# A change to a kernel

A Trainium2 kernel in Tile. Each change is traced through the code before it is run; then its result is given, and at the end why.

## The inputs

From the reference program:

~~~python
D_MODEL = 1024
BATCH = 1
SEQ = 512
DEPTH = 1
HEAD_DIM = 64
ROPE_DIM = HEAD_DIM // 4
ROPE_THETA = 500000.0
Q_BLOCK = 128
A_HEADS = 8
A_KV_RANK = 256
A_TOPK_MAX = 256
IDX_HEADS = 8
IDX_DIM = 32
IDX_ROPE = IDX_DIM // 4
B_PATTERNS = ((128, 1), (512, 4), (2048, 16))
B_HEADS_PER_GROUP = 4
B_HEADS = B_HEADS_PER_GROUP * len(B_PATTERNS)
N_EXPERTS = 64
TOP_K = 8
N_GROUPS = 8
TOPK_GROUPS = 4
D_EXPERT = 256
D_SHARED = 256
ROUTED_SCALE = 2.5
MOE_BLOCK = 128
ALPHA = (2.0 * DEPTH) ** 0.25
BETA = (8.0 * DEPTH) ** -0.25
LN_EPS = 1e-5
RMS_EPS = 1e-6
IN_SIZES = (A_HEADS * HEAD_DIM, A_KV_RANK, ROPE_DIM, IDX_HEADS * IDX_DIM, IDX_DIM, IDX_HEADS,
            B_HEADS * HEAD_DIM, B_HEADS * HEAD_DIM, B_HEADS * HEAD_DIM, D_MODEL, D_MODEL)
IN_TOTAL = sum(IN_SIZES)
V_COL_BLOCK = 8
kernel_name = 'hybrid_dsa_dilated_moe_deepnorm'
~~~

The reference program's inputs, by name, type and shape:

~~~text
x: float32 [1, 512, 1024]
positions: int32 [1, 512]
w_in: float32 [1, 1024, 5432]
b_gate: float32 [1, 2048]
g_kv: float32 [1, 256]
w_uk: float32 [1, 256, 8, 48]
w_uv: float32 [1, 256, 8, 64]
w_branch_a: float32 [1, 512, 1024]
w_branch_b: float32 [1, 256, 1024]
w_o: float32 [1, 1024, 1024]
ln1_g: float32 [1, 1024]
ln1_b: float32 [1, 1024]
w_router: float32 [1, 1024, 64]
router_bias: float32 [1, 64]
w1_e: float32 [1, 64, 1024, 256]
w3_e: float32 [1, 64, 1024, 256]
w2_e: float32 [1, 64, 256, 1024]
ws1: float32 [1, 1024, 256]
ws3: float32 [1, 1024, 256]
ws2: float32 [1, 256, 1024]
ln2_g: float32 [1, 1024]
ln2_b: float32 [1, 1024]
~~~

## The kernel

This version passes the check below. Parts that the changes do not touch are left out, as marked.

~~~python
import math
from contextlib import ExitStack
import numpy as np
import concourse.bass as bass
import concourse.tile as tile
from concourse import mybir
F32 = mybir.dt.float32
F32R = mybir.dt.float32r
BF16 = mybir.dt.bfloat16
I32 = mybir.dt.int32
AF = mybir.ActivationFunctionType
OP = mybir.AluOpType
AX = mybir.AxisListType
PSUM = bass.MemoryType.PSUM
DRAM = bass.MemoryType.DRAM
S, D = 512, 1024
NE = 64
N_STAT = 4
N_SOLO = 2
N_TILE = N_STAT + N_SOLO + (NE - N_STAT - N_SOLO) // 2
ALPHA = 2.0 ** 0.25
NEG = -1.0e30
FILL = -3.0e38
REPL = -3.4e38
MAGIC = 12582912.0
TWO_PI = 6.283185307179586
# ... lines 27 to 29 left out
PI_LIM = 3.1415925
_C = {}
# ... lines 32 to 36 left out
NCST = _n
NCST1 = _C["ident"][0]
def const_pack():
# ... lines 40 to 42 left out
    def put(k, v):
        c[:, _C[k][0]:_C[k][1]] = v
# ... lines 45 to 62 left out
    put("rq", np.where((np.arange(128) // 64)[None, :] == (np.arange(128) // 64)[:, None], np.tile(rq, 2)[None], -7.0))
# ... lines 64 to 73 left out
    def kp(w):
        k = w.shape[0] // 128
        return np.ascontiguousarray(w.reshape(k, 128, -1).transpose(1, 0, 2))
# ... lines 77 to 115 left out
def hybrid_layer_kernel(tc, xT, xn, pos, w_idx, w_blk, w_uk, w_uv, w_ab, w_o, w_r, w_s13, w_s2, w_e, ln, b_gate,
# ... lines 117 to 119 left out
    V, A, T, G = nc.vector, nc.scalar, nc.tensor, nc.gpsimd
    mm = T.matmul
    cpool = es.enter_context(tc.tile_pool(name="cpool", bufs=1))
    pages = es.enter_context(tc.tile_pool(name="pages", bufs=16))
    spp = es.enter_context(tc.tile_pool(name="spp", bufs=3))
    xtp = es.enter_context(tc.tile_pool(name="xtp", bufs=2))
    w4 = es.enter_context(tc.tile_pool(name="w4", bufs=2))
    w2 = es.enter_context(tc.tile_pool(name="w2", bufs=7))
    sm = es.enter_context(tc.tile_pool(name="sm", bufs=2))
    ppj = es.enter_context(tc.tile_pool(name="ppj", bufs=4, space=PSUM))
    pss = es.enter_context(tc.tile_pool(name="pss", bufs=2, space=PSUM))
    pst = es.enter_context(tc.tile_pool(name="pst", bufs=1, space=PSUM))
    pso = es.enter_context(tc.tile_pool(name="pso", bufs=1, space=PSUM))
    dpool = es.enter_context(tc.tile_pool(name="dpool", bufs=1, space=DRAM))
    def page(shape, dt=F32, name="pg"):
        return pages.tile([128] + shape, dt, name=name, tag="g")
    def page_x(shape, dt=F32, name="px"):
        return xtp.tile([128] + shape, dt, name=name, tag="x")
    def t4(shape, dt=F32, name="t4"):
        return w4.tile([128] + shape, dt, name=name, tag="a")
    def t2(shape, dt=F32, name="t2"):
        return w2.tile([128] + shape, dt, name=name, tag="a")
    def small(shape, name, dt=F32, bufs=2):
        return sm.tile([128] + shape, dt, name=name, tag=name, bufs=bufs)
    def pj(name="pj"):
        return ppj.tile([128, 512], F32, name=name, tag="pj")
    def ps_s(name="ps_s"):
        return pss.tile([128, 512], F32, name=name, tag="s")
    def ps_t(dt=F32, n=512, name="ps_t"):
        return pst.tile([128, n], dt, name=name, tag="t")
    def ps_o(name="ps_o"):
        return pso.tile([128, 512], F32, name=name, tag="o")
    def weave(a, na, b, nb):
        acc = 0.0
        for _ in a:
            acc += nb / na
            while acc >= 1.0:
                acc -= 1.0
                next(b, None)
    def drain(g):
        for _ in g:
            pass
    xh = [page([4, 512], F32R, name=f"xh{i}") for i in range(2)]
    xl = [page([4, 512], F32R, name=f"xl{i}") for i in range(2)]
    def split_to(hi, lo, raw, eng=None):
        A.copy(hi, raw)
        (eng or V).tensor_tensor(lo, raw, hi, op=OP.subtract)
# ... lines 167 to 169 left out
    def load_x(i):
        xr = page([4, 512], name="xr")
        for q in range(4):
            nc.sync.dma_start(xr[:, q], xT[:, 4 * i + q])
            split_to(xh[i][:, q], xl[i][:, q], xr[:, q])
            yield
    c_all = cpool.tile([128, NCST - NCST1], F32, name="c_all")
# ... lines 177 to 179 left out
    tok_b = cpool.tile([128, 4, 2], BF16, name="tok_b")
    pos_i = cpool.tile([128, 8], I32, name="pos_i")
    bgh = cpool.tile([128, 16], F32, name="bgh")
    gkv = cpool.tile([128, 2], F32, name="gkv")
    rb = cpool.tile([128, NE], F32, name="rb")
    def C(k):
        a, b = _C[k]
        return c_t1[:, a:b] if b <= NCST1 else c_all[:, a - NCST1:b - NCST1]
    ident = C("ident")
    identr = cpool.tile([128, 128], F32R, name="identr")
    identb = cpool.tile([128, 128], BF16, name="identb")
    ut_b = cpool.tile([128, 128], BF16, name="ut_b")
    ones_b = cpool.tile([128, 128], BF16, name="ones_b")
# ... lines 193 to 204 left out
        V.tensor_scalar(bgh, bgh, 0.5, None, op0=OP.mult)
    sp_tags = [("sp", 3)]
    def work_tile(shape, dt, name):
        tag, bufs = sp_tags[0]
        sp_tags.append(sp_tags.pop(0))
        return spp.tile([128] + shape, dt, name=name, tag=tag, bufs=bufs)
    def parts(sp, a):
        return [sp[:, i].rearrange("p (a b) -> p a b", a=a) for i in range(2)]
    def split(raw, n, name="sp", eng=None, own=False):
        sp = page([2, n], F32R, name=name) if own else work_tile([2, n], F32R, name)
        hi, lo = parts(sp, raw.shape[1])
        split_to(hi, lo, raw, eng)
        return hi, lo
    feed, fed, ready = [], [0, 0, 0], []
    SPLITS, LOADS = 2, 4
# ... lines 220 to 222 left out
            def load(k=k, n=n, raw=[]):
                if not raw:
                    for _ in range(n if xload is not None else 0):
                        next(xload, None)
                    raw.append(page([n, N], name="raw"))
                    nc.sync.dma_start(raw[0], src[:, k:k + n])
                return raw[0]
# ... lines 230 to 251 left out
    def sub():
        if subs:
            lo, raw, hi = subs.pop(0)
            V.tensor_tensor(lo, raw, hi, op=OP.subtract)
    def x_nat(part, kt, c):
        return part[kt // 4][:, kt % 4, c * 128:(c + 1) * 128]
    def x_perm(part, kt, c):
        return part[kt // 4][:, kt % 4, c::4]
    def mm3(o_, ah, al, bh, bl, start, stop):
        mm(o_, lhsT=ah, rhs=bh, start=start, stop=False)
        mm(o_, lhsT=ah, rhs=bl, start=False, stop=False)
        mm(o_, lhsT=al, rhs=bh, start=False, stop=stop)
    late = []
    def flush():
        if late:
            next(late.pop(0), None)
# ... lines 268 to 290 left out
    def proj_tok(N, xsel, done):
        def prod(p_, kt, hi, lo, c):
            mm3(p_, xsel(xh, kt, c), xsel(xl, kt, c), hi, lo, kt == 0, kt == 7)
        return block(N, prod, done)
    cs = cpool.tile([128, 2, 8, 8], F32, name="cs")
    csi = cpool.tile([128, 2, 4, 4], F32, name="csi")
# ... lines 297 to 311 left out
        V.tensor_tensor(ang, ang, kk, op=OP.add)
# ... lines 313 to 315 left out
    def rope(q, H, nf, cos, sin):
        x = q.rearrange("p h (a f) -> p h a f", a=2)
        sh = [128, H, 2, nf]
        n = H * 2 * nf
        tmp = t2([2, n], name="rope")
        ta, tb = [tmp[:, i].rearrange("p (h a f) -> p h a f", h=H, a=2) for i in range(2)]
        V.tensor_tensor(ta, x, cos.unsqueeze(1).unsqueeze(1).broadcast_to(sh), op=OP.mult)
        V.tensor_tensor(tb, x, sin.unsqueeze(1).unsqueeze(1).broadcast_to(sh), op=OP.mult)
        V.tensor_tensor(x[:, :, 0], ta[:, :, 0], tb[:, :, 1], op=OP.subtract)
        V.tensor_tensor(x[:, :, 1], ta[:, :, 1], tb[:, :, 0], op=OP.add)
    def rsqrt(v, n, name):
        i_ = small([n], name + "_i", I32)
        V.tensor_single_scalar(i_, v.bitcast(I32), 1, op=OP.arith_shift_right)
        V.tensor_scalar(i_, i_, -1.0, float(0x5f3759df), op0=OP.mult, op1=OP.add)
        r_ = i_.bitcast(F32)
        q_ = small([n], name + "_q")
        for it in range(3):
# ... lines 333 to 338 left out
        return r_
    def rsqrt1(v, name):
        i_ = small([1], name + "_i", I32)
        V.tensor_single_scalar(i_, v.bitcast(I32), 1, op=OP.arith_shift_right)
        V.tensor_scalar(i_, i_, -1.0, float(0x5f3759df), op0=OP.mult, op1=OP.add)
        r_ = i_.bitcast(F32)
        vh = small([1], name + "_v")
        V.tensor_scalar(vh, v, -0.5, None, op0=OP.mult)
        for it in range(3):
            q_ = small([1], name + f"_q{it}")
            V.scalar_tensor_tensor(q_, r_, vh, r_, op0=OP.mult, op1=OP.mult)
            n_ = small([1], name + f"_n{it}")
            V.scalar_tensor_tensor(n_, q_, 1.5, r_, op0=OP.add, op1=OP.mult)
            r_ = n_
        return r_
    iqT = [page_x([4, 512], F32R, name=f"iqT{i}") for i in range(2)]
    iw_sb = cpool.tile([128, 4, 8], F32, name="iw_sb")
    ixs = {}
    def idx_done(c, ps):
        ix = t2([312], name="ix")
        A.copy(ix, ps[:, :312])
        ixs[c] = ix
    def idx_post():
        for c in range(4):
# ... lines 363 to 381 left out
            for h2 in range(2):
                pt = ps_t(F32R) if h2 else pso.tile([128, 512], F32R, name="ps_o", tag="o")
# ... lines 384 to 388 left out
            pt = pso.tile([128, 512], F32R, name="ps_o", tag="o")
# ... lines 390 to 415 left out
    def topk():
        for c in (1, 2, 3):
            acc = selb[c]
            for _ in range(16):
                m8 = small([8], "m8")
                V.max(out=m8, in_=acc)
                V.match_replace(out=acc, in_to_replace=m8, in_values=acc, imm_value=REPL)
                yield
            V.tensor_scalar(acc, acc, -3.2e38, NEG, op0=OP.is_gt, op1=OP.mult)
            chosen.add(c)
# ... lines 426 to 429 left out
    def ckv_done(c, ps):
        A.copy(ckr[:, c], ps[:, 0:256])
        A.copy(bv0[:, c], ps[:, 256:512])
        junk = t2([256], name="junk")
        V.tensor_tensor_reduce(out=junk, in0=ckr[:, c], in1=ckr[:, c], scale=1.0, scalar=0.0, op0=OP.mult,
                               op1=OP.add, accum_out=ssq[:, c:c + 1])
# ... lines 436 to 441 left out
        for _ in range(7):
# ... lines 443 to 451 left out
        def f(c, ps):
            qt = t2([8, 64], name="qt")
            A.copy(qt.rearrange("p h d -> p (h d)"), ps)
            yield
            rope(qt[:, :, 0:16], 8, 8, cs[:, 0, off + c], cs[:, 1, off + c])
            yield
            pt = ps_t()
            for j in range(4):
                T.transpose(pt[:, j * 128:(j + 1) * 128], qt[:, 2 * j:2 * j + 2].rearrange("p h d -> p (h d)"),
                            ident)
            A.copy(dst[:, :, c * 128:(c + 1) * 128], pt.rearrange("p (j q) -> p j q", j=4))
            yield
# ... lines 464 to 466 left out
    def uk_pieces():
        def load(uraw=[]):
            if not uraw:
                uraw.append(page([2, 2, 512], name="uraw"))
                nc.sync.dma_start(uraw[0][:, 0], w_uk)
                nc.sync.dma_start(uraw[0][:, 1], w_uv)
            return uraw[0]
        feed.extend((load, i, 1024, 0) for i in range(2))
    def ukuv():
        _, uh, ul = take()
# ... lines 477 to 484 left out
        _, uh, ul = take()
# ... lines 486 to 495 left out
    def gates(b):
        g_ = page([4, 512], name="gt")
        gt.append(g_)
        def prod(p_, kt, hi, lo, q):
            qs = slice(q * 128, (q + 1) * 128)
            mm3(p_, hi[:, qs], lo[:, qs], xh[kt // 4][:, kt % 4], xl[kt // 4][:, kt % 4], kt == 0, kt == 7)
        def done(q, p_):
            d = 2 * b + q % 2 + (8 if q >= 2 else 0)
            A.activation(g_[:, q], p_, AF.Tanh, scale=0.5, bias=bgh[:, d:d + 1])
        return block(512, prod, done)
    def along(b, n=1):
        for _ in range(n):
            next(b, None)
    def softmax_rows(ps, n, bias, mx, den, aw):
        nms = []
        for hh in range(2):
            V.tensor_tensor_reduce(out=aw[:, hh, :n], in0=ps[hh][:, :n], in1=bias, scale=1.0, scalar=-3.4e38, op0=OP.add,
                                   op1=OP.max, accum_out=mx[hh])
            nms.append(small([1], "nm", bufs=4))
            V.tensor_scalar(nms[hh], mx[hh], -0.125, None, op0=OP.mult)
        for hh in range(2):
            A.activation(aw[:, hh, :n], aw[:, hh, :n], AF.Exp, scale=0.125, bias=nms[hh], accum_out=den[hh])
# ... lines 518 to 534 left out
    def rows_of(aw, hh, n):
        return aw[:, 2, hh * n:(hh + 1) * n] if n <= 256 else aw[:, 2 + hh, :n]
    def att_tile():
        return spp.tile([128, 4, 512], F32, name="aw", tag="aw", bufs=2)
# ... lines 539 to 553 left out
    HALF = [slice(0, 64), slice(64, 128)]
    aoT = [None, None]
    def sparse_jobs():
        aoT[:] = [page([4, 512], F32R, name=f"aoT{i}") for i in range(2)]
        po = {}
        def job(c, j):
# ... lines 560 to 571 left out
            for hh in range(2):
                L = aw[:, hh, :n]
# ... lines 574 to 590 left out
    st0 = cpool.tile([128, 4, 2, 4], F32, name="st0")
    st1 = cpool.tile([128, 4, 2, 4], F32, name="st1")
    stn = cpool.tile([128, 4, 2, 4], F32, name="stn")
    boT = [None]
    ods = []
    def dilated_jobs(grp):
# ... lines 597 to 601 left out
        def job(c, j):
# ... lines 603 to 636 left out
            if j == 1:
                A.copy(od[:, grp, :, cc], po[c][:, :256].rearrange("p (j q) -> p j q", j=2))
        return [job(c, j) for c in range(4) for j in range(2)]
    def dilated_join():
        od = ods[0]
        std = dpool.tile([S, 8], F32, name="std")
        nc.sync.dma_start(std.rearrange("(i r) f -> i r f", r=4), st1.rearrange("p r a h -> p r (a h)"))
        nc.sync.dma_start(stn.rearrange("p c a h -> p c (a h)"), std.rearrange("(c p) f -> p c f", p=128))
        mj = small([4, 4], "mj", bufs=1)
        V.tensor_tensor(mj, st0[:, :, 0], stn[:, :, 0], op=OP.max)
        wgt = small([2, 4, 4], "wgt", bufs=1)
        V.tensor_tensor(wgt[:, 0], st0[:, :, 0], mj, op=OP.subtract)
        V.tensor_tensor(wgt[:, 1], stn[:, :, 0], mj, op=OP.subtract)
        A.activation(wgt, wgt, AF.Exp, scale=0.125)
        dj = small([2, 4, 4], "dj", bufs=1)
        V.tensor_tensor(dj[:, 0], wgt[:, 0], st0[:, :, 1], op=OP.mult)
# ... lines 653 to 658 left out
        for j in range(2):
            pw = []
            for g in range(2):
                p_ = ps_s()
                for c in range(4):
                    wx = t2([2, 64], name="wx")
                    V.tensor_copy(wx, wgt[:, g, c, 2 * j:2 * j + 2].unsqueeze(2).broadcast_to([128, 2, 64]))
                    T.transpose(p_[:, c * 128:(c + 1) * 128], wx.rearrange("p a b -> p (a b)"), ident)
                pw.append(p_)
            bo = t2([512], name="bo")
            V.tensor_tensor(bo, od[:, 0, j], pw[0], op=OP.mult)
            bo1 = t2([512], name="bo1")
            V.tensor_tensor(bo1.rearrange("p (i r) -> p i r", r=4), od[:, 1, j].rearrange("p (r i) -> p i r", r=4),
                            pw[1].rearrange("p (i r) -> p i r", r=4), op=OP.mult)
# ... lines 673 to 676 left out
    def ab_load(b):
        raw = page([6, 256], name="rab")
        nc.sync.dma_start(raw, w_ab[b])
        lo_ = t4([2, 512], F32R, name="spb")
        hb, lb = [lo_[:, i].rearrange("p (a b) -> p a b", a=2) for i in range(2)]
        ha = split(raw[:, 0:4], 1024, "spa")
        split_to(hb, lb, raw[:, 4:6])
        return ha, (hb, lb)
    def branches(b, sab):
        g_ = gt[b]
        hl = sab[b]
        for d in range(2):
            ds_ = slice(d * 128, (d + 1) * 128)
            pa, pb = ps_s(), (ps_t() if d == 0 else ps_o())
            for k in range(4):
                mm3(pa, hl[0][0][:, k, ds_], hl[0][1][:, k, ds_], aoT[0][:, k], aoT[1][:, k], k == 0, k == 3)
            yield
            for k in range(2):
                mm3(pb, hl[1][0][:, k, ds_], hl[1][1][:, k, ds_], boT[0][:, 0, k], boT[0][:, 1, k], k == 0, k == 1)
            if d == 0 and b < 3:
                sab.append(ab_load(b + 1))
            ga, gb = g_[:, d], g_[:, 2 + d]
            V.scalar_tensor_tensor(ga, ga, 1.0, pa, op0=OP.add, op1=OP.mult)
# ... lines 700 to 702 left out
            for t in range(2):
                tt = slice(256 * t, 256 * t + 256)
                A.activation(mh[t][:, kd], ga[:, tt], AF.Copy, scale=0.5)
                V.scalar_tensor_tensor(ml[t][:, kd], ga[:, tt], 0.5, mh[t][:, kd], op0=OP.mult, op1=OP.subtract)
            yield
    def expert_load(q, eid=None, eng=()):
        src = w_e[q:q + 1] if eid is None else w_e[bass.ds(nc.sync.value_load(eid[0:1, bass.ds(q, 1)], min_val=0,
                                                                             max_val=NE - 1), 1)]
        r = []
        for i in range(3):
            t_ = page([2048], name="we")
            (G if i in eng else nc.sync).dma_start(t_, src[:, :, i * 2048:(i + 1) * 2048].rearrange("a p f -> p (a f)"))
            r.append(t_)
        return r
    def xl_all():
        yield from load_x(0)
        yield from load_x(1)
        load_consts()
        yield
        rope_tables()
    xld = xl_all()
    pieces(w_idx, 312, (1, 1, 2, 2, 2), xld)
    for j in (0, 5, None, 1, 2, 3, 4, 6, 7, 8, 9):
        if j is None:
            uk_pieces()
        else:
            pieces(w_blk[j], 512)
    with tc.manual_schedule(engines={mybir.EngineType.SP}):
        drain(proj_tok(312, x_nat, idx_done))
        drain(xld)
    def fill():
        yield from proj_tok(512, x_nat, ckv_done)
# ... lines 735 to 743 left out
        bv12 = dst["bv12"] = page([4, 512], name="bv12")
        yield from proj_tok(512, x_perm, lambda c, ps: A.copy(bv12[:, c], ps))
        for b in range(4):
            yield from gates(b)
    with tc.manual_schedule(engines={mybir.EngineType.PE, mybir.EngineType.DVE}):
        f_ = fill()
        ip, cn, sc_, tk = idx_post(), ckv_norm(), scores(), topk()
        for n in range(16):
            next(f_)
            if n >= 4:
                along(ip)
        drain(ip)
        for n in range(16):
            next(f_)
            along(cn)
            if n >= 1:
                along(sc_)
        drain(cn)
        for n in range(34):
            next(f_)
            along(sc_)
            if n == 10:
                drain(sc_)
            if n > 10:
                along(tk)
        bursts(dilated_jobs(0), f_, lambda job: 2, tk)
        sj = sparse_jobs()
        bursts(sj, f_, lambda job: 3 if job in sj[12:] else 2, tk)
    with tc.manual_schedule(engines={mybir.EngineType.PE}):
        bursts(dilated_jobs(1), f_, lambda job: 2)
        dj_ = dilated_join()
        next(dj_)
        for _ in range(12):
            next(f_, None)
        for _ in range(2):
            next(dj_)
            for _ in range(2):
                next(f_, None)
        mh[:] = [page([8, 256], F32R, name=f"mh{i}") for i in range(2)]
        ml[:] = [page([8, 256], F32R, name=f"ml{i}") for i in range(2)]
        sab = [ab_load(0)]
        drain(f_)
        sp_tags[:] = [("sp", 3), ("aw", 2), ("sp", 3), ("aw", 2), ("sp", 3)]
        for b in range(4):
            drain(branches(b, sab))
    def ln_bcast(i, name, eng=None):
        t_ = page([2, D], name=name)
        (eng or nc.scalar).dma_start(t_, bass.AP(tensor=ln.tensor, offset=ln.offset + 2 * i * D, ap=[[0, 128], [1, 2 * D]]))
        return t_
    def layer_norm(z, gb, o_, name):
        bs = small([2, 6], name + "_bs")
        for i in range(2):
            V.bn_stats(bs[:, i], z[:, i * 512:(i + 1) * 512])
        mv = small([2], name + "_mv")
        V.bn_aggr(mv, bs)
        ve = small([1], name + "_ve")
        V.tensor_scalar(ve, mv[:, 1:2], 1e-5, None, op0=OP.add)
        r_ = rsqrt1(ve, name)
        V.scalar_tensor_tensor(z, z, mv[:, 0:1], gb[:, 0], op0=OP.subtract, op1=OP.mult)
        V.scalar_tensor_tensor(o_, z, r_, gb[:, 1], op0=OP.mult, op1=OP.add)
    wts = {}
    ln1 = ln_bcast(0, "ln1")
    h_sb = [page_x([2, D], name=f"h{i}") for i in range(2)]
    hT = []
    s13, s2 = [], []
    wr_sb = t2([8, NE], name="wr_sb")
    nc.scalar.dma_start(wr_sb, w_r)
    pos1 = cpool.tile([128, 4, N_TILE], F32, name="pos1")
    pos0 = cpool.tile([128, 4, N_STAT], F32, name="pos0")
    hD = dpool.tile([S, D], F32, name="hD")
    accD = dpool.tile([S, D], F32, name="accD")
    HQ = 1
    HV = 1
    YG = 0
    hz = [h_sb[1 - c // 2][:, c % 2] for c in range(4)]
    OST = (1,2,5,8)
    GA = 2
    FL = (4,2,1,5,0,2,1)
    wo_sp = []
    def wo_pieces():
        for half in range(2):
            for k in (0, 4):
                raw = page([4, 512], name="raw")
                nc.sync.dma_start(raw, w_o[half][:, k:k + 4])
                for j in (0, 2):
                    yield half, k + j, split(raw[:, j:j + 2], 1024, "wo", own=len(wo_sp) >= 5)
    def wo_tile(c):
        ct = slice(c % 2 * 128, c % 2 * 128 + 128)
        ps = [pj() for _ in range(2)]
        src = wo_pieces() if c == 0 else iter(wo_sp)
        for half, k, (hi, lo) in src:
            if c == 0:
                wo_sp.append((half, k, (hi, lo)))
            if k == 0:
                hs = slice(half * 512, (half + 1) * 512)
                xt_ = t2([512], name="xt_")
                nc.scalar.dma_start(xt_, xn[:, c, hs])
            for r in range(2):
# ... lines 842 to 847 left out
    xsel = cpool.tile([128, 4, 4, NE], BF16, name="xsel")
    def route(c):
        cc = slice(c * 128, (c + 1) * 128)
        pl = ps_s()
        for kt in range(8):
            mm(pl[:, :NE], lhsT=hT[c // 2][:, c % 2, kt], rhs=wr_sb[:, kt], start=(kt == 0), stop=(kt == 7))
        yield
        rt = t2([4, NE], name="rt")
        s_, bi, wr_ = rt[:, 0], rt[:, 1], rt[:, 2]
        A.activation(s_, pl[:, :NE], AF.Tanh, scale=0.5)
        V.tensor_scalar(s_, s_, 0.5, 0.5, op0=OP.mult, op1=OP.add)
        V.tensor_tensor(bi, s_, rb, op=OP.add)
# ... lines 860 to 866 left out
        V.max(out=top, in_=gs)
        V.memset(top[:, 4:8], -REPL)
        rk = small([8], "rk")
        V.match_replace(out=rk, in_to_replace=top, in_values=gs, imm_value=REPL)
        V.tensor_scalar(rk, rk, -3.2e38, NEG, op0=OP.is_gt, op1=OP.mult)
        V.tensor_tensor(bg, bg, rk.unsqueeze(2).broadcast_to([128, 8, 8]), op=OP.add)
        e8 = small([8], "e8")
        V.max(out=e8, in_=bi)
        V.match_replace(out=bi, in_to_replace=e8, in_values=bi, imm_value=REPL)
# ... lines 876 to 879 left out
        V.tensor_reduce(ws, s_, axis=AX.X, op=OP.add)
        V.reciprocal(ws, ws)
        V.tensor_scalar(s_, s_, ws, 2.5, op0=OP.mult, op1=OP.mult)
        V.tensor_copy(xsel[:, c, 1], s_)
        V.tensor_tensor(wr_, s_, xsel[:, c, 1], op=OP.subtract)
        V.tensor_copy(xsel[:, c, 2], wr_)
        V.tensor_tensor(wr_, wr_, xsel[:, c, 2], op=OP.subtract)
        V.tensor_copy(xsel[:, c, 3], wr_)
    def h_rows(c):
        layer_norm(hz[c], ln1, hz[c], "ln1")
        (nc.scalar if HQ else nc.sync).dma_start(hD[c * 128:(c + 1) * 128], hz[c])
        yield
        if c % 2 == 0:
            hT.append(page([2, 8, 128], name=f"hT{c // 2}"))
        for q in range(2):
            pt = ps_t() if q == 0 else ps_o()
            for k in range(4):
                kk_ = 4 * q + k
                T.transpose(pt[:, k * 128:(k + 1) * 128], hz[c][:, kk_ * 128:(kk_ + 1) * 128], ident)
            dst_ = hT[c // 2][:, c % 2, 4 * q:4 * q + 4].rearrange("p k t -> p (k t)")
            if q and c == 3 and HV:
                V.tensor_copy(dst_, pt)
            else:
                A.copy(dst_, pt)
        yield
        ro = route(c)
        yield next(ro)
        ya = t4([D], name="ya")
        if YG:
            G.tensor_scalar(ya, hz[c], ALPHA, None, op0=OP.mult)
        else:
            A.activation(ya, hz[c], AF.Copy, scale=ALPHA)
        nc.scalar.dma_start(accD[c * 128:(c + 1) * 128], ya)
        yield from ro
    def places(dst_, selx, n):
        pp = ps_o()
        for c in range(4):
            for c2 in range(c + 1):
                mm(pp[:, c * n:(c + 1) * n], lhsT=(ut_b if c2 == c else ones_b), rhs=selx[:, c2], start=(c2 == 0),
                   stop=(c2 == c))
        V.tensor_tensor(dst_, pp[:, :4 * n].rearrange("p (c e) -> p c e", c=4), selx, op=OP.mult)
    tws = cpool.tile([128, 4, N_STAT, 3], BF16, name="tws")
    def one_hot(pos_, i):
        oh = t2([4, 128], BF16, name="oh")
        V.tensor_tensor(oh, C("iota1").unsqueeze(1).broadcast_to([128, 4, 128]),
                        pos_[:, :, i].unsqueeze(2).broadcast_to([128, 4, 128]), op=OP.is_equal)
        return oh
    def slot_mm(oh, qs, tw_):
        pl = ps_o()
        if qs is None or tw_ is not None:
            for c in range(4):
                mm(pl[:, 0:2], lhsT=oh[:, c], rhs=tok_b[:, c], start=(c == 0), stop=(c == 3))
        if tw_ is not None:
            for c in range(4):
                mm(pl[:, 2:2 + 3 * len(qs)], lhsT=oh[:, c],
                   rhs=tw_[:, c, qs[0]:qs[0] + len(qs)].rearrange("p q a -> p (q a)"), start=(c == 0), stop=(c == 3))
        return pl
    def slot_rows(pl):
        lo_ = small([1], "li", bufs=4)
        V.tensor_scalar(lo_, pl[:, 1:2], 512.0, None, op0=OP.add)
        ii = small([1], "ii", I32, bufs=8)
        V.tensor_tensor(ii, pl[:, 0:1], lo_, op=OP.add)
        return ii
    def slot_weights(pl, n):
        wv = small([2], "wv", bufs=8)
        V.tensor_reduce(wv[:, :n], pl[:, 2:2 + 3 * n].rearrange("p (q a) -> p q a", a=3), axis=AX.X, op=OP.add)
        return wv
    def tile_list(oh, qs, tw_):
        pl = slot_mm(oh, qs, tw_)
        return [slot_rows(pl), slot_weights(pl, len(qs))]
    tiles = [[q] for q in range(N_STAT + N_SOLO)]
    tiles += [[q, q + 1] for q in range(N_STAT + N_SOLO, NE, 2)]
    lists = {}
    Pm = cpool.tile([128, 128], BF16, name="Pm")
    eid = cpool.tile([1, NE], I32, name="eid")
    tw = cpool.tile([128, 4, NE, 3], BF16, name="tw")
    selq = cpool.tile([128, 4, NE], BF16, name="selq")
    selt = cpool.tile([128, 4, N_TILE], BF16, name="selt")
    def order():
        seld = t2([4, 2, NE], BF16, name="seld")
        V.tensor_copy(seld, xsel[:, :, 0].unsqueeze(2).broadcast_to([128, 4, 2, NE]))
        pc = ps_o()
        for c in range(4):
            mm(pc[:, 0:NE], lhsT=ones_b, rhs=xsel[:, c, 0], start=(c == 0), stop=(c == 3))
        for c in range(4):
            mm(pc[:, NE:NE + 2], lhsT=seld[:, c].rearrange("p a e -> p (a e)"), rhs=ones_b[:, 0:2], start=(c == 0),
               stop=(c == 3))
        cn = small([NE + 2], "cn", bufs=1)
        A.copy(cn, pc[:, 0:NE + 2])
        V.memset(cn[:, 0:N_STAT], -1.0)
        own = cn[:, NE:NE + 1]
        b1 = small([NE], "b1", bufs=1)
        V.scalar_tensor_tensor(b1, cn[:, 0:NE], own, C("lte"), op0=OP.is_equal, op1=OP.mult)
        V.scalar_tensor_tensor(b1, cn[:, 0:NE], own, b1, op0=OP.is_gt, op1=OP.add)
        rk = small([1], "rke", bufs=1)
        V.tensor_reduce(rk, b1, axis=AX.X, op=OP.add)
        sc = C("stat")
        V.tensor_scalar(rk, rk, sc[:, 0:1], sc[:, 1:2], op0=OP.mult, op1=OP.add)
        V.tensor_scalar(Pm, C("rq"), rk, None, op0=OP.is_equal)
        ecol = small([1], "ecol", BF16, bufs=1)
        V.tensor_copy(ecol, sc[:, 2:3])
        yield
        pe = ps_o()
        mm(pe[0:1, 0:NE], lhsT=ecol[0:NE], rhs=Pm[0:NE, 0:NE], start=True, stop=True)
        V.tensor_copy(eid, pe[0:1, 0:NE])
        pt = ps_t(BF16, 1024)
        for c in range(4):
            for a in range(2):
                T.transpose(pt[:, (2 * c + a) * 128:(2 * c + a + 1) * 128],
                            xsel[:, c, 2 * a:2 * a + 2].rearrange("p a e -> p (a e)"), identb)
        xT_ = t2([1024], BF16, name="xselT")
        A.copy(xT_, pt)
        yield
        for a in range(2):
            pq = pj()
            for c in range(4):
                mm(pq[:, c * 128:(c + 1) * 128], lhsT=xT_[:, (2 * c + a) * 128:(2 * c + a + 1) * 128], rhs=Pm,
                   start=True, stop=True)
            pv = pq.rearrange("p (c b e) -> p c b e", c=4, b=2)
            if a == 0:
                A.copy(selq, pv[:, :, 0])
                V.tensor_copy(tw[:, :, :, 0], pv[:, :, 1])
            else:
                V.tensor_copy(tw[:, :, :, 1], pv[:, :, 0])
                A.copy(tw[:, :, :, 2], pv[:, :, 1])
        q0 = N_STAT + N_SOLO
        V.tensor_copy(selt[:, :, :q0], selq[:, :, :q0])
# ... lines 1007 to 1010 left out
    nbi = cpool.tile([1, NE + 1], I32, name="nbi")
    def spill():
        q0 = N_STAT + N_SOLO
        pc = ps_o()
        for c in range(4):
            mm(pc[0:1, 0:N_TILE], lhsT=ones_b[:, 0:1], rhs=selt[:, c], start=(c == 0), stop=(c == 3))
        nt = t2([3, N_TILE], name="nt")[0:1]
        for b in range(3):
            V.tensor_scalar(nt[:, b], pc[0:1, 0:N_TILE], 128.5 + 128.0 * b, None, op0=OP.is_gt)
# ... lines 1020 to 1023 left out
        V.tensor_copy(nbi[:, q0 + 1:NE:2], nt[:, 0, q0:])
        nm_ = t2([1], name="nmx")[0:1]
        V.tensor_reduce(nm_, nt[:, 0], axis=AX.X, op=OP.max)
        V.tensor_copy(nbi[:, NE:NE + 1], nm_)
    xgs, xts = {}, {}
    def gather_rows(ii, xg):
        G.indirect_dma_start(out=xg, out_offset=None, in_=hD[:, :],
                             in_offset=bass.IndirectOffsetOnAxis(ap=ii[:, 0:1], axis=0),
                             bounds_check=S - 1, oob_is_err=False)
        return xg
    def gather(i):
        xgs[i] = gather_rows(lists[i][0], xg2[i // 2 % (GA - 1)][:, i % 2])
    def xpose_to(xt, xg, q):
        pt = ps_t()
        for k in range(4):
            kk_ = 4 * q + k
            T.transpose(pt[:, k * 128:(k + 1) * 128], xg[:, kk_ * 128:(kk_ + 1) * 128], ident)
        split_to(xt[:, 0, 4 * q:4 * q + 4], xt[:, 1, 4 * q:4 * q + 4], pt.rearrange("p (k t) -> p k t", k=4))
    def xpose(i, q):
        if q == 0:
            xts[i] = page_x([2, 8, 128], F32R, name="xt")
        xpose_to(xts[i], xgs[i], q)
    def act_si(ph, w_):
        si = t2([256], name="si")
        A.activation(si, ph[:, 0:256], AF.Silu)
        V.scalar_tensor_tensor(si, si, w_, ph[:, 256:512], op0=OP.mult, op1=OP.mult)
        return si
    def act_t(si):
        pt = ps_o()
        for f in range(2):
            T.transpose(pt[:, f * 128:(f + 1) * 128], si[:, f * 128:(f + 1) * 128], ident)
        at = t2([2, 2, 128], F32R, name="at")
        split_to(at[:, 0], at[:, 1], pt[:, :256].rearrange("p (f t) -> p f t", f=2))
        return at
    def finish(ii, py, last=False):
        y = t4([D], name="y")
        for n in range(2):
            if n and last:
                V.tensor_copy(y[:, n * 512:(n + 1) * 512], py[n])
            else:
                A.copy(y[:, n * 512:(n + 1) * 512], py[n])
        G.indirect_dma_start(out=accD[:, :], out_offset=bass.IndirectOffsetOnAxis(ap=ii[:, 0:1], axis=0),
                             in_=y, in_offset=None, compute_op=OP.add, bounds_check=S - 1, oob_is_err=False)
    sh_si = {}
    def shared(c):
        cc = slice(c * 128, (c + 1) * 128)
        p_ = pj()
        for kt in range(8):
            mm(p_, lhsT=hT[c // 2][:, c % 2, kt], rhs=s13[kt // 4][:, kt % 4], start=(kt == 0), stop=(kt == 7))
            yield
        si = t2([256], name="si")
        A.activation(si, p_[:, :256], AF.Silu)
        V.tensor_tensor(si, si, p_[:, 256:], op=OP.mult)
        sh_si[c] = si
    def shared_out(c):
        pt = ps_o()
        for f in range(2):
            T.transpose(pt[:, f * 128:(f + 1) * 128], sh_si[c][:, f * 128:(f + 1) * 128], ident)
        at = t2([2, 128], name="ats")
        A.copy(at, pt[:, :256].rearrange("p (f t) -> p f t", f=2))
        yield
        y = t4([D], name="ys")
        for n in range(2):
            py = pj()
            for f in range(2):
                mm(py, lhsT=at[:, f], rhs=s2[0][:, f, n * 512:(n + 1) * 512], start=(f == 0), stop=(f == 1))
                yield
            A.copy(y[:, n * 512:(n + 1) * 512], py)
        G.dma_start(accD[c * 128:(c + 1) * 128], y, accum_op=OP.add)
    def shared_all():
        yield from shared(0)
        yield from shared(1)
        yield from shared_out(0)
        yield from shared(2)
        yield from shared_out(1)
        yield from shared(3)
        yield from shared_out(2)
        yield
        yield from shared_out(3)
    sh_rest = shared_all()
    def fill_sh(n):
        for _ in range(n):
            next(sh_rest, None)
    LOOK = 2
    SHE = 2
    OHP = 1
    AHEAD = 4
    def prefetch(q):
        if q < NE and q not in wts:
            wts[q] = expert_load(q, None if q < N_STAT else eid)
    WL = ((),(0,),(),(1,),())
    EG = (0,1,2)
    PL = 5
    tile_of = {q: i for i, tl in enumerate(tiles) for q in tl}
    steps = []
    TE = 0
    for q in range(NE + 1):
        if q == NE - 1 and TE:
            steps += [(q - 1, 4), (q - 1, 5)] + [(q, p_) for p_ in range(4)]
            continue
        for p_ in range(4):
            if q < NE:
                steps.append((q, p_))
            if q > 0 and p_ in (2, 3):
                steps.append((q - 1, 2 + p_))
    pieces, lpend = {}, []
    todo = iter(steps)
    def split_next(eng=None):
        st_ = next(todo, None)
        if st_ is None:
            return
        q, p_ = st_
        if p_ == 0 and eng is None:
            for j in range(q + AHEAD + 1):
                prefetch(j)
        wp = wts[q][p_ // 2].rearrange("p (k n) -> p k n", k=4)
        pieces[st_] = split(wp[:, 2 * (p_ % 2):2 * (p_ % 2) + 2], 1024, eng=eng)
    A.activation(small([1], "warm", bufs=1), ident[:, 0:1], AF.Silu)
    with tc.manual_schedule(engines={mybir.EngineType.PE, mybir.EngineType.SP, mybir.EngineType.Pool}):
        ch = [h_rows(c) for c in range(4)]
        for c in range(4):
            for n, _ in enumerate(wo_tile(c)):
                if c and n in (0, 7):
                    next(ch[c - 1], None)
                elif c > 1 and n in (1, 2, 3):
                    next(ch[c - 2], None)
            for j in WL[c]:
                wts[j] = expert_load(j)
            if c == 0:
                for i in range(2):
                    s13.append(page([4, 512], name=f"s13{i}"))
                    nc.sync.dma_start(s13[i], w_s13[:, 4 * i:4 * i + 4])
                s2.append(page([2, D], name="s2"))
                nc.sync.dma_start(s2[0], w_s2)
        for j in WL[4]:
            wts[j] = expert_load(j)
        xg2 = [page([2, D], name=f"xg{i}") for i in range(GA - 1)]
        for _ in range(PL):
            split_next(G)
        next(ch[3])
        fill_sh(4)
        drain(ch[2])
        for x_ in xg2:
            G.memset(x_, 0.0)
        for n in FL[:3]:
            fill_sh(n)
            next(ch[3])
        fill_sh(FL[3])
        places(pos0, xsel[:, :, 0, 0:N_STAT], N_STAT)
        ohs = [one_hot(pos0, 0)]
        fill_sh(FL[4])
        for i in range(2):
            if i:
                ohs.append(one_hot(pos0, 1))
            lists[i] = [slot_rows(slot_mm(ohs[i], None, None))]
            gather(i)
        if 2 not in wts:
            wts[2] = expert_load(2, None, EG)
        drain(ch[3])
        for j in range(3):
            V.tensor_copy(tws[:, :, :, j], xsel[:, :, 1 + j, 0:N_STAT])
        ohs.append(one_hot(pos0, 2))
        fill_sh(FL[5])
        lists[2] = tile_list(ohs[2], tiles[2], tws)
        xpose(0, 0)
        fill_sh(1)
        xpose(0, 1)
        gather(2)
        ohs.append(one_hot(pos0, 3))
        od_ = order()
        next(od_)
        lists[3] = tile_list(ohs[3], tiles[3], tws)
        fill_sh(FL[6])
    for q in range(AHEAD):
        prefetch(q)
    LG = (1,)
    dummies, ln2 = [], []
    phs, sis, ats, pys = {}, {}, {}, {}
    with tc.manual_schedule():
        for n, (q, p_) in enumerate(steps):
            i = tile_of[q]
            first, last = q == tiles[i][0], q == tiles[i][-1]
            if n in OST:
                next(od_, None)
            if n in (2, 3):
                lists[n - 2] += tile_list(ohs[n - 2], tiles[n - 2], tws)[1:]
            if lpend and p_ == 3:
                j, oh = lpend.pop()
                lists[j] = tile_list(oh, tiles[j], tw)
            if p_ == 0 and first and n and i + GA < len(tiles):
                gather(i + GA)
            j = i + GA + 1
            if first and p_ == 1 + OHP and N_STAT <= j < len(tiles):
                lpend.append((j, one_hot(pos1, j)))
            if n == max(OST) + 1:
                spill()
            if i and n % SHE == 0 and next(sh_rest, 1) == 1 and not ln2:
                ln2.append(ln_bcast(1, "ln2", nc.sync))
                for i_ in range(5):
                    dummies.append(page([2048], name=f"dum{i_}"))
                    nc.sync.dma_start(dummies[-1][:, :8], pos.bitcast(F32))
            if p_ == 4 and q == NE - 2 and TE:
                sis[q] = act_si(phs.pop(q), lists[i][1][:, q - tiles[i][0]:][:, 0:1])
                ats[q] = act_t(sis.pop(q))
            if p_ == 0 and q > 0 and q - 1 in phs:
                sis[q - 1] = act_si(phs.pop(q - 1), lists[tile_of[q - 1]][1][:, q - 1 - tiles[tile_of[q - 1]][0]:][:, 0:1])
            while len(pieces) <= LOOK and len(pieces) < len(steps) - n:
                split_next()
            hi, lo = pieces.pop((q, p_))
            if p_ < 4:
                if p_ == 0:
                    phs[q] = ps_s()
                for r in range(2):
                    k = 2 * p_ + r
                    mm3(phs[q], xts[i][:, 0, k], xts[i][:, 1, k], hi[:, r], lo[:, r], k == 0, k == 7)
            else:
                f = p_ - 4
                if first and f == 0:
                    pys[i] = [pj(), pj()]
                for n_ in range(2):
                    mm3(pys[i][n_], ats[q][:, 0, f], ats[q][:, 1, f], hi[:, n_], lo[:, n_], first and f == 0,
                        last and f == 1)
                if last and f == 1:
                    finish(lists[i][0], pys.pop(i), n == len(steps) - 1)
            if p_ == 1 and q - 1 in sis:
                ats[q - 1] = act_t(sis.pop(q - 1))
            if p_ == 1 and last and i + 1 < len(tiles):
                xpose(i + 1, 0)
            if p_ == 4 and q + 2 < NE and q + 1 == tiles[tile_of[q + 1]][-1]:
                xpose(tile_of[q + 1] + 1, 1)
            if q == 0 and p_ == 2:
                xpose(1, 1)
            if q == NE - 1 and p_ == 3:
                sis[q] = act_si(phs.pop(q), lists[i][1][:, q - tiles[i][0]:][:, 0:1])
                ats[q] = act_t(sis.pop(q))
            if n == len(steps) - 4:
                for d_ in dummies:
                    G.memset(d_[:, :8], 0.0)
    def overflow():
        q0 = N_STAT + N_SOLO
        with tc.If(nc.values_load(nbi[0:1, NE:NE + 1], min_val=0, max_val=3) > 0):
            posq = t2([4, NE], name="posq")
            V.tensor_copy(posq[:, :, :q0], pos1[:, :, :q0])
            V.tensor_copy(posq[:, :, q0::2], pos1[:, :, q0:])
            V.tensor_copy(posq[:, :, q0 + 1::2], pos1[:, :, q0:])
            with tc.For_i(0, NE, 1) as q:
                with tc.If(nc.values_load(nbi[0:1, bass.ds(q, 1)], min_val=0, max_val=3) > 0):
                    w_ = expert_load(q, eid)
                    pc, wc = t2([4, 1], name="pc"), t2([4, 1, 3], BF16, name="wc")
                    V.tensor_copy(pc, posq[:, :, bass.ds(q, 1)])
                    V.tensor_copy(wc, tw[:, :, bass.ds(q, 1)])
                    for b in range(1, 4):
                        pb = t2([4, 1], name="pb")
                        V.tensor_scalar(pb, pc, -128.0 * b, None, op0=OP.add)
                        ii, wv = tile_list(one_hot(pb, 0), [0], wc)
                        xg = page([D], name="xgo")
                        G.memset(xg, 0.0)
                        gather_rows(ii, xg)
                        xt = page_x([2, 8, 128], F32R, name="xt")
                        xpose_to(xt, xg, 0)
                        xpose_to(xt, xg, 1)
                        ph = ps_s()
                        for p_ in range(4):
                            hi, lo = split(w_[p_ // 2].rearrange("p (k n) -> p k n", k=4)[:, 2 * (p_ % 2):][:, :2], 1024)
                            for r in range(2):
                                k = 2 * p_ + r
                                mm3(ph, xt[:, 0, k], xt[:, 1, k], hi[:, r], lo[:, r], k == 0, k == 7)
                        at = act_t(act_si(ph, wv[:, 0:1]))
                        py = [pj(), pj()]
                        for f in range(2):
                            hi, lo = split(w_[2].rearrange("p (k n) -> p k n", k=4)[:, 2 * f:2 * f + 2], 1024)
                            for n_ in range(2):
                                mm3(py[n_], at[:, 0, f], at[:, 1, f], hi[:, n_], lo[:, n_], f == 0, f == 1)
                        finish(ii, py)
    overflow()
    zs = [page([D], name="z") for _ in range(4)]
    mv = small([4, 2], "mv2", bufs=1)
    for c in range(4):
        nc.sync.dma_start(zs[c], accD[c * 128:(c + 1) * 128])
    rs = []
    for c in range(4):
        bs = small([2, 6], "bs2", bufs=4)
        for i in range(2):
            V.bn_stats(bs[:, i], zs[c][:, i * 512:(i + 1) * 512])
        V.bn_aggr(mv[:, c], bs)
        V.scalar_tensor_tensor(zs[c], zs[c], mv[:, c, 0:1], ln2[0][:, 0], op0=OP.subtract, op1=OP.mult)
        ve = small([1], "ve2", bufs=4)
        V.tensor_scalar(ve, mv[:, c, 1:2], 1e-5, None, op0=OP.add)
        r_ = rsqrt1(ve, ("ln1", "ln2")[c % 2])
        if c in LG:
            A.activation(zs[c], zs[c], AF.Copy, scale=r_)
            G.tensor_tensor(zs[c], zs[c], ln2[0][:, 1], op=OP.add)
        else:
            V.scalar_tensor_tensor(zs[c], zs[c], r_, ln2[0][:, 1], op0=OP.mult, op1=OP.add)
        nc.sync.dma_start(out[c * 128:(c + 1) * 128], zs[c])
    es.close()
_ORDER = ["xT", "xn", "pos", "w_idx", "w_blk", "w_uk", "w_uv", "w_ab", "w_o", "w_r", "w_s13", "w_s2", "w_e", "ln",
          "b_gate", "g_kv", "rbias", "cst"]
def kernel(**inputs):
    import concourse.bacc as _bacc
    from concourse.bass_utils import run_bass_kernel_spmd as _run
    nc = _bacc.Bacc("TRN2", target_bir_lowering=False, num_devices=1, dynamic_dma_scratch_size=2048)
    packed = pack_inputs(inputs)
    arrays, args = {}, []
    for name in _ORDER:
        a = np.ascontiguousarray(packed[name])
        arrays[f"in_{name}_dram"] = a
        args.append(nc.dram_tensor(f"in_{name}_dram", a.shape, mybir.dt.from_np(a.dtype), kind="ExternalInput").ap())
    args.append(nc.dram_tensor("out_0_dram", (S, D), F32, kind="ExternalOutput").ap())
    with tile.TileContext(nc) as tc:
        hybrid_layer_kernel(tc, *args)
    r = _run(nc, [arrays], core_ids=[0])
    return r.results[0]["out_0_dram"].reshape(1, S, D)
~~~

## The check

Each version is built for the chip and then run in the instruction-level simulator with its race detector on. The run must end, and the outputs must be finite and agree with the reference within bounds. A version can fail by a data race, a semaphore race, a deadlock, NaN or inf, wrong values, a read of memory that it has not written, or a refusal by the build. The simulator fills memory that was never written with NaN and refuses most reads of bytes that still belong to an earlier tile. Tile gives a tile its slot at its first write; tiles of one tag take their slots in the order in which the code first writes them, while other ready work may be reordered; a deadlock over slots is found when the kernel is built.

## Change 1, to the kernel above

~~~diff
--- before.py
+++ after.py
@@ -934,11 +934,13 @@
                 mm(pl[:, 2:2 + 3 * len(qs)], lhsT=oh[:, c],
                    rhs=tw_[:, c, qs[0]:qs[0] + len(qs)].rearrange("p q a -> p (q a)"), start=(c == 0), stop=(c == 3))
         return pl
+    rowf, last_rows = [], []
     def slot_rows(pl):
         lo_ = small([1], "li", bufs=4)
         V.tensor_scalar(lo_, pl[:, 1:2], 512.0, None, op0=OP.add)
         ii = small([1], "ii", I32, bufs=8)
         V.tensor_tensor(ii, pl[:, 0:1], lo_, op=OP.add)
+        rowf[:] = [(pl, lo_)]
         return ii
     def slot_weights(pl, n):
         wv = small([2], "wv", bufs=8)
@@ -1210,6 +1212,10 @@
             if lpend and p_ == 3:
                 j, oh = lpend.pop()
                 lists[j] = tile_list(oh, tiles[j], tw)
+                if j == len(tiles) - 1:
+                    rf = small([1], "rowf", bufs=1)
+                    V.tensor_tensor(rf, rowf[0][0][:, 0:1], rowf[0][1], op=OP.add)
+                    last_rows.append(rf)
             if p_ == 0 and first and n and i + GA < len(tiles):
                 gather(i + GA)
             j = i + GA + 1
@@ -1243,8 +1249,8 @@
                 for n_ in range(2):
                     mm3(pys[i][n_], ats[q][:, 0, f], ats[q][:, 1, f], hi[:, n_], lo[:, n_], first and f == 0,
                         last and f == 1)
-                if last and f == 1:
-                    finish(lists[i][0], pys.pop(i), n == len(steps) - 1)
+                if last and f == 1 and i < len(tiles) - 1:
+                    finish(lists[i][0], pys.pop(i))
             if p_ == 1 and q - 1 in sis:
                 ats[q - 1] = act_t(sis.pop(q - 1))
             if p_ == 1 and last and i + 1 < len(tiles):
@@ -1259,6 +1265,13 @@
             if n == len(steps) - 4:
                 for d_ in dummies:
                     G.memset(d_[:, :8], 0.0)
+        yb = page([D + 512], name="yb")
+        y, back = yb[:, :D], yb[:, D:].rearrange("p (c t) -> p c t", c=4)
+        for c in range(4):
+            V.tensor_scalar(back[:, c], C("iota1"), last_rows[0], 1.0 - 128.0 * c, op0=OP.subtract, op1=OP.is_equal)
+        py = pys.pop(len(tiles) - 1)
+        A.copy(y[:, :512], py[0])
+        V.tensor_copy(y[:, 512:], py[1])
     def overflow():
         q0 = N_STAT + N_SOLO
         with tc.If(nc.values_load(nbi[0:1, NE:NE + 1], min_val=0, max_val=3) > 0):
@@ -1297,25 +1310,68 @@
                         finish(ii, py)
     overflow()
     zs = [page([D], name="z") for _ in range(4)]
-    mv = small([4, 2], "mv2", bufs=1)
-    for c in range(4):
-        nc.sync.dma_start(zs[c], accD[c * 128:(c + 1) * 128])
-    rs = []
-    for c in range(4):
-        bs = small([2, 6], "bs2", bufs=4)
-        for i in range(2):
-            V.bn_stats(bs[:, i], zs[c][:, i * 512:(i + 1) * 512])
-        V.bn_aggr(mv[:, c], bs)
-        V.scalar_tensor_tensor(zs[c], zs[c], mv[:, c, 0:1], ln2[0][:, 0], op0=OP.subtract, op1=OP.mult)
-        ve = small([1], "ve2", bufs=4)
-        V.tensor_scalar(ve, mv[:, c, 1:2], 1e-5, None, op0=OP.add)
-        r_ = rsqrt1(ve, ("ln1", "ln2")[c % 2])
-        if c in LG:
-            A.activation(zs[c], zs[c], AF.Copy, scale=r_)
-            G.tensor_tensor(zs[c], zs[c], ln2[0][:, 1], op=OP.add)
-        else:
+    with tc.manual_schedule():
+        for c in range(4):
+            nc.sync.dma_start(zs[c], accD[c * 128:(c + 1) * 128])
+        zp = {}
+        def sums(c):
+            zp[c] = [(ps_s if c == 1 else pj)() for _ in range(2)]
+            for n_ in range(2):
+                mm(zp[c][n_], lhsT=ident, rhs=zs[c][:, n_ * 512:(n_ + 1) * 512], start=True, stop=False)
+            for n_ in range(2):
+                mm(zp[c][n_], lhsT=back[:, c], rhs=y[:, n_ * 512:(n_ + 1) * 512], start=False, stop=True)
+        mvs, chains = {}, {}
+        def stats(c):
+            bs = small([2, 6], "bs2")
+            for i in range(2):
+                V.bn_stats(bs[:, i], zp[c][i])
+                yield
+            mvs[c] = small([2], "mv2")
+            V.bn_aggr(mvs[c], bs)
+            yield
+        def rs_chain(c):
+            ve = small([1], "ve2")
+            V.tensor_scalar(ve, mvs[c][:, 1:2], 1e-5, None, op0=OP.add)
+            yield
+            i_ = small([1], "rs_i", I32)
+            V.tensor_single_scalar(i_, ve.bitcast(I32), 1, op=OP.arith_shift_right)
+            vh = small([1], "rs_v")
+            V.tensor_scalar(vh, ve, -0.5, None, op0=OP.mult)
+            yield
+            V.tensor_scalar(i_, i_, -1.0, float(0x5f3759df), op0=OP.mult, op1=OP.add)
+            yield
+            r_ = i_.bitcast(F32)
+            for it in range(3):
+                q_ = small([1], f"rs_q{it}")
+                V.scalar_tensor_tensor(q_, r_, vh, r_, op0=OP.mult, op1=OP.mult)
+                yield
+                n_ = small([1], f"rs_n{it}")
+                V.scalar_tensor_tensor(n_, q_, 1.5, r_, op0=OP.add, op1=OP.mult)
+                r_ = n_
+                yield r_
+        def centre(c):
+            for i in range(2):
+                h_ = slice(i * 512, (i + 1) * 512)
+                V.scalar_tensor_tensor(zs[c][:, h_], zp[c][i], mvs[c][:, 0:1], ln2[0][:, 0, h_], op0=OP.subtract,
+                                       op1=OP.mult)
+                yield
+        for c in range(3):
+            sums(c)
+        drain(stats(0))
+        for c in range(4):
+            ch_ = rs_chain(c)
+            for _ in range(2):
+                next(ch_)
+            for k, _ in enumerate(centre(c)):
+                r_ = next(ch_)
+            if c == 0:
+                sums(3)
+            for _ in (stats(c + 1) if c < 3 else ()):
+                r_ = next(ch_)
+            for r_ in ch_:
+                pass
             V.scalar_tensor_tensor(zs[c], zs[c], r_, ln2[0][:, 1], op0=OP.mult, op1=OP.add)
-        nc.sync.dma_start(out[c * 128:(c + 1) * 128], zs[c])
+            nc.sync.dma_start(out[c * 128:(c + 1) * 128], zs[c])
     es.close()
 _ORDER = ["xT", "xn", "pos", "w_idx", "w_blk", "w_uk", "w_uv", "w_ab", "w_o", "w_r", "w_s13", "w_s2", "w_e", "ln",
           "b_gate", "g_kv", "rbias", "cst"]
~~~

### Trace

1. The diff in order.
   - `slot_rows` stores `(pl, lo_)` in the Python list `rowf`.
   - When list `j == len(tiles) - 1` is built, one add writes `rf` (tag "rowf", one slot, [128,1] F32).
   - `finish` is skipped for the last tile.
   - After the step loop, `yb` (tag "g", [1536]) receives the selector `back` (4 x 128) and the last tile's `y` (1024).
   - The tail becomes a manual schedule. `sums` adds `zs` and the last tile in PSUM (tags "pj" and "s"), and `stats`, `rs_chain` and `centre` replace the old layer norm. Tags bs2, mv2 and ve2 change slot counts, and rs_* tags are new.

2. Does `rf` come from the right list, while its sources still hold? Lists are queued at `p_ == 2` for `j = i + 3` and popped at the next `p_ == 3`, so the last, j = 34 of 35 tiles, is popped during tile 31. `tile_list` calls `slot_rows` once, so `rowf` holds that call's `pl` and `lo_`. The add follows before another `ps_o()` is written. `pl` has one slot, and `rf` is one more reader ahead of its release. The add has one PSUM tensor input and one SBUF input, which the Trainium skill (PSUM) permits. Later calls, in `overflow`, only change the Python list.

3. Does `back` place rows correctly? The row is `pl[:,0] + (pl[:,1] + 512)`, the same sum as `ii`, kept in F32. An empty slot matches no token, so both products are 0 and its row is 512. The packing of "iota1" is left out, but `one_hot` matches it against the position lists, whose values are products of an inclusive count (`ut_b`, `ones_b`) and the selection, hence 1-based; that fits t + 1 at column t. The test is t + 1 - row == 1 - 128c, so row = 128c + t. For row 130: c = 1, t = 2 gives 3 - 130 = -127, which equals 1 - 128. For row 512, t + 1 - 512 runs from -511 to -384, while the targets are 1, -127, -255 and -383. The nearest miss is by one, and no column matches.

4. Can an empty slot put NaN in the product, since 0 times NaN is not 0? `xg2` is zeroed by `G.memset(x_, 0.0)` before gathering, and a skipped row keeps older finite rows. The slot weights sum to 0 there, so `act_si` multiplies finite values by 0. `y` is finite on all 128 partitions.

5. Is `pys` still held when copied? The final steps are (63,4) and (63,5), both on tile 34. `pys[34]` was made at (62,4), since `first and f == 0` belongs to expert 62. The last product sets `last and f == 1`; then `pys.pop(34)` is copied, half by ScalarE and half by VectorE, from different banks. This happens ahead of `overflow`, and Tile's slot release keeps the overflow's own "pj" tiles from overwriting it.

6. Does `yb` fit and get a slot? It takes 1536 x 4 = 6144 bytes, and tag "g" already has [2048] F32 tiles of 8192, so the slot size is unchanged. Its first write, `back[:, 0]`, comes after all expert loads of the step loop and after the five dummies' last access at `len(steps) - 4`. Later it lives beside `ln2`, four `zs`, and inside `overflow` three weight pages and one `xgo`. Sixteen slots cover that; `yb` waits on nothing that waits on it.

7. Is the total still complete and ordered? `zs` is loaded from `accD` after `overflow`, through DRAM tile accesses that Tile tracks, so every remaining scatter is included. Only tile 34's base slots are absent, and `back` adds them: out[t] = sum over slots of back[s,c,t] * y[s]. Overflow tiles of experts 62 and 63 (b = 1 to 3) still go through `finish`. Nothing is counted twice.

8. Do the PSUM slots of `sums` close into a cycle? Each tile is 512 F32, one bank. c = 0 takes two of the four "pj" slots, c = 1 both "s" slots, c = 2 the other two "pj" slots. `sums(3)` needs c = 0's slots. On VectorE, `stats(0)` and `centre(0)` are both written before `sums(3)` on TensorE, and neither needs c = 3. `stats(3)` comes in trip c = 2, after `sums(3)`. The order is acyclic.

9. Are the accumulation flags safe? Both halves start first, then both add with `start=False`, but the halves lie in separate banks. The skill's PSUM page says `first_mm` clears only the bank holding its output, so neither start reaches the other. The operands `ident`, `zs`, `back` and `y` are all F32, with 128 rows and 512 columns.

10. Does the hand interleave leave `r_` finished? `rs_chain` yields nine times: ve; shift with vh; magic; then q and n three times. Trip c = 0: two `next`, then two from `centre` (yields 3 and 4), three from `stats(1)` (5, 6, 7), then the `for` takes 8 and 9. Yield 9 returns the third n. Trip c = 2 is the same. At c = 3 no stats follow, and the `for` takes 5 to 9, ending on the third n. The intermediate `None` values are never used as operands. Every name is written before its read: `mvs[c]` is filled by `stats(c)` one trip earlier, or by `drain(stats(0))`.

11. Do the small tags conflict? `mv2` has two slots; `mvs[c+2]` is written after `centre(c)` has read `mvs[c]`. `bs2` is consumed by `bn_aggr` in its own trip. Eight rs_* tags with two slots replace the eight "ln2_*" tags that `rsqrt1` made, so they add no growth.

12. Are the VectorE forms legal? `bn_stats` reads one [128,512] PSUM tile. `centre` takes PSUM `zp`, a [128,1] SBUF scalar and SBUF `ln2`, so one PSUM tensor. Its write over `zs[c]` follows the matmuls that read it, because it depends on their result through `mvs[c]`. The removed `LG` path takes no wait with it that the remaining VectorE write needs, since Tile orders that write and the output DMA.

13. Forecast: no fault was found. The riskiest new access is `sums(3)` writing c = 0's banks while VectorE works; it is closed by `centre(0)` being fully written before `sums(3)` and by Tile's slot release. Remaining doubt lies in the left-out constant packing and in rounding of the F32 products.

Verdict before the run: it passes the check (chance of passing: 88 in 100).

### Result

The version passed the check.

## Why change 1 passed

A near version deadlocked:

~~~text
DeadlockException: Deadlock detected!
Tile xt_11008 (needed by I-10933, BassTileConditionalBlock from kernel.py::1273) is waiting for a slot of tag 'x' of pool 'xtp' (bufs=2); only 1 of that tag's slots is held (by xt_10790), but this control-flow block can't start until as many are free as its body uses.
If the tiles on a line above must be live at the same time, raise bufs= for their tag or give some of them another tag.
  line 1393, in kernel: with tile.TileContext(nc) as tc:
~~~

From that version to this one:

~~~diff
--- before.py
+++ after.py
@@ -1202,7 +1202,6 @@
     dummies, ln2 = [], []
     phs, sis, ats, pys = {}, {}, {}, {}
-    CUT = steps.index((tiles[-2][-1], 5)) + 1
-    def routed(n0, n1):
-        for n, (q, p_) in list(enumerate(steps))[n0:n1]:
+    with tc.manual_schedule():
+        for n, (q, p_) in enumerate(steps):
             i = tile_of[q]
             first, last = q == tiles[i][0], q == tiles[i][-1]
@@ -1264,9 +1263,14 @@
                 sis[q] = act_si(phs.pop(q), lists[i][1][:, q - tiles[i][0]:][:, 0:1])
                 ats[q] = act_t(sis.pop(q))
-            if n == CUT - 1:
+            if n == len(steps) - 4:
                 for d_ in dummies:
                     G.memset(d_[:, :8], 0.0)
-    with tc.manual_schedule():
-        routed(0, CUT)
+        yb = page([D + 512], name="yb")
+        y, back = yb[:, :D], yb[:, D:].rearrange("p (c t) -> p c t", c=4)
+        for c in range(4):
+            V.tensor_scalar(back[:, c], C("iota1"), last_rows[0], 1.0 - 128.0 * c, op0=OP.subtract, op1=OP.is_equal)
+        py = pys.pop(len(tiles) - 1)
+        A.copy(y[:, :512], py[0])
+        V.tensor_copy(y[:, 512:], py[1])
     def overflow():
         q0 = N_STAT + N_SOLO
@@ -1310,12 +1314,4 @@
         for c in range(4):
             nc.sync.dma_start(zs[c], accD[c * 128:(c + 1) * 128])
-        routed(CUT, len(steps))
-        back = t2([4, 128], name="back")
-        for c in range(4):
-            V.tensor_scalar(back[:, c], C("iota1"), last_rows[0], 1.0 - 128.0 * c, op0=OP.subtract, op1=OP.is_equal)
-        y = t4([D], name="y")
-        py = pys.pop(len(tiles) - 1)
-        A.copy(y[:, :512], py[0])
-        V.tensor_copy(y[:, 512:], py[1])
         zp = {}
         def sums(c):
~~~

The riskiest place is the boundary at `overflow()`: any slot held across it is unavailable to the `tc.If` body. In change 1 every entry of `steps` runs before that call. The final readers of the last tile's `xts[34]`, the products at (63, 0) to (63, 3), are therefore ahead of the block, and the copies into `y` empty `pys[34]` before it too. The new values that must cross are `yb` in tag "g" (16 slots, with `ln2` also held) and no tile of tag 'x'.

The near version cut the loop at `CUT`, just after (61, 5), and ran `routed(CUT, len(steps))` behind `overflow()`. `xpose(i + 1, 0)` at (61, 1) and `xpose(tile_of[q + 1] + 1, 1)` at (60, 4) had already written the last tile's transposed rows, which (63, 0) to (63, 3) still had to read. The message shows such a holder, `xt_10790`, likely `xts[34]`, in a pool of two. The body writes `page_x(..., name="xt")` for three values of `b`, and the block waits until as many slots are free as its body uses. One held slot was enough to stop it: the block waited for a release that only code after it could give.

The rule comes from the message; the cut and its readers come from the code.

On a chip. No chip run of this version is shown, and a pass in the simulator leaves that open.

The trace in hindsight. The outcome was reached without the deciding check: no step counts tag 'x' across `overflow()`. Step 5 comes nearest, placing the `pys` copies "ahead of `overflow`", and step 6 asks the slot question for tag "g" alone. Step 13 names `sums(3)` as riskiest; the near run failed elsewhere.

Step 6 is false in "three weight pages and one `xgo`": `for b in range(1, 4)` creates three `xgo` tiles per body, so six tiles of tag "g". With `yb` and `ln2` that is eight of 16, so its conclusion stands. Step 9 is false in giving all four operands 512 columns: `ident` and `back[:, c]` are 128 by 128, and only the halves of `zs` and `y` have 512.

Step 3 leans on left-out lines for the packing of "iota1" and the position lists; the pass settles those for the simulator's inputs, as it does the rounding doubt of step 13.

To carry over. When work is moved to either side of a Tile conditional block, list each tile written before it and read after it, and compare the slots left in that tag with those the body uses; one held slot of two stopped the near version.
